# A change to a kernel

A Trainium2 kernel in raw Bass. Each change is traced through the code before it is run; then its result is given, and at the end why.

## The inputs

From the reference program:

~~~python
D_MODEL = 1024
BATCH = 1
SEQ = 256
DEPTH = 2
HEAD_DIM = 64
ROPE_DIM = HEAD_DIM // 4
ROPE_THETA = 500000.0
NORM_EPS = 1e-6
Q_BLOCK = 128
D_FF = 4 * D_MODEL
A_HEADS = 8
A_NOPE = HEAD_DIM - ROPE_DIM
A_KV_RANK = 256
IDX_HEADS = 8
IDX_DIM = 64
TOPK_MAX = 256
B_HEADS = 8
C_HEADS = 16
C_KV_GROUPS = 2
C_HPG = C_HEADS // C_KV_GROUPS
CMP_LEN = 32
CMP_STRIDE = 16
CMP_HIDDEN = 2 * HEAD_DIM
SEL_LEN = 64
SEL_N_MAX = 16
WINDOW = 512
N_BRANCH = 3
FORCE_SCORE = 1e4
AB_WIDTHS = (A_HEADS * HEAD_DIM, A_KV_RANK, ROPE_DIM, IDX_HEADS * IDX_DIM, IDX_DIM, IDX_HEADS,
             B_HEADS * HEAD_DIM, B_HEADS * HEAD_DIM, B_HEADS * HEAD_DIM, B_HEADS)
AB_IN = sum(AB_WIDTHS)
C_WIDTHS = (C_HEADS * HEAD_DIM,) + (C_KV_GROUPS * HEAD_DIM,) * 6 + (C_HEADS * N_BRANCH,)
C_IN = sum(C_WIDTHS)
MIX_WIDTH_AB = (A_HEADS + B_HEADS) * HEAD_DIM
MIX_WIDTH_C = C_HEADS * HEAD_DIM
N_EVEN = (DEPTH + 1) // 2
N_ODD = DEPTH // 2
DEPTH_2 = 1
N_MIXERS = 2
EXPAND = 2
EPS = 1e-6
def setup_inputs(seed=0):
    out = dict(first_inputs(seed))
    for name, value in second_inputs(seed + 1).items():
        if name != "x":
            out[name + "_2"] = value
    return out
def setup_inputs(seed=0):
    import zlib
    import numpy as np
    out = dict(_drawn_inputs(seed))
    spreads = {}
    factors = {'a_kv_norm': 8.0,
     'a_kidx_norm': 3.246,
     'c_b_gate': 4.165,
     'c_pe_k': 21.963,
     'c_pe_v': 8.0,
     'l0_norm_g_2': 3.899,
     'l0_q_norm_g_2': 8.0,
     'l0_k_norm_g_2': 8.0,
     'l0_lam_q1_2': 8.0,
     'l0_lam_k1_2': 8.0,
     'l0_lam_q2_2': 32.544,
     'l0_lam_k2_2': 26.04,
     'l0_head_norm_g_2': 23.799}
    for name, (base, spread) in spreads.items():
        noise = np.random.default_rng([zlib.crc32(name.encode()), seed]).standard_normal(out[name].shape)
        drawn = base * np.exp(spread * noise) if base else spread * noise
        out[name] = __import__('jax').numpy.asarray(drawn.astype(out[name].dtype))
    for name, factor in factors.items():
        out[name] = (out[name] * factor).astype(out[name].dtype)
    return out
~~~

## The kernel

This version passes the check below. Parts that the changes do not touch are left out, as marked.

~~~python
from contextlib import ExitStack
import numpy as np
import concourse.bass as bass
from concourse import mybir
F32 = mybir.dt.float32
F32R = mybir.dt.float32r
ALU = mybir.AluOpType
ACT = mybir.ActivationFunctionType
AX = mybir.AxisListType
P = 128
SEQ = 256
T = SEQ // P
D = 1024
KD = D // P
DFF = 4096
HD = 64
ROPE = 16
HALF = ROPE // 2
SCALE = HD ** -0.5
EPS = 1e-6
NEG = -1e30
PICKED = -3e38
A_HEADS = B_HEADS = IDX_HEADS = 8
KV_RANK = 256
NOPE = HD - ROPE
AB_W = (512, 256, 16, 512, 64, 8, 512, 512, 512, 8)
(AQ, ACKV, AKR, AQI, AKI, AWI, BQ, BK, BV, BF, AB_IN) = np.cumsum((0,) + AB_W).tolist()
N_KEEP = 64
C_HEADS = 16
CG = 2
HPG = C_HEADS // CG
C_W = (1024, 128, 128, 128, 128, 128, 128, 48)
(CQ, CKC, CVC, CKS, CVS, CKW, CVW, CGL, C_IN) = np.cumsum((0,) + C_W).tolist()
CMP_LEN, CMP_STRIDE = 32, 16
N_CMP = (SEQ - CMP_LEN) // CMP_STRIDE + 1
NJ = CMP_LEN // 2
L_HEADS = 16
L_SCALE = SCALE * HD
BRANCH = 2048
VDIM = 128
LAM_0 = 0.8 - 0.6
STEPS = 4
HPS = L_HEADS // STEPS
UW = 1024
RAW = 5
SPLIT = 4
LEAD = 3
GW = 512
U_AB = 0
U_KV = U_AB + 4 * 6
U_ABO = U_KV + 2
U_M0 = U_ABO + 8
FT = DFF // P
U_C = U_M0 + 2 * FT
U_CMP = U_C + 4 * 4
U_CO = U_CMP + 4
U_M1 = U_CO + 8
U_L = U_M1 + 2 * FT
UPS = 20
UNITS = U_L + UPS * STEPS
TPP, PASSES = 10, 3
assert UPS % RAW == UPS % SPLIT == 0 and 2 * TPP == UPS and TPP * PASSES == FT - 2
G_AB, G_KV, G_ABO, G_C, G_CO, G_L = 0, 6, 8, 10, 14, 16
def left(g):
    return g - min(max(g - G_ABO, 0), 2) - min(max(g - G_CO, 0), 2)
H_AB, H_M0, H_C, H_M1, H_F = 4, 8, 12, 16, 18
H_END = H_F + 4 * STEPS
KEYS = P + SEQ
C_ID = 0
C_TRI = C_ID + P
C_CAUS = C_TRI + P
C_DIST = C_CAUS + KEYS
C_COS = C_DIST + KEYS
C_SIN = C_COS + T * HALF
C_CB = C_SIN + T * HALF
C_CM = C_CB + T * N_CMP
C_BM = C_CM + T * N_CMP
C_SEL = C_BM + HPG
C_SLOPE = C_SEL + B_HEADS * P
C_ALL = C_SLOPE + L_HEADS
G_ATTN0, G_MLP0, G_ATTN1, G_MLP1, G_L0, G_KVN = 0, 8, 16, 24, 32, 40
PE_K, PE_V, W2K, W2V = 42, 58, 74, 138
GQ, GK = 202, 203
COL_ALL = 204
R_W = (8, 64, 48, 64, 64, 64, 64, 128, 1024)
# ... lines 86 to 111 left out
    def __init__(self, eng, sem):
        self.eng, self.sem, self.n = eng, sem, 0
    def link(self, *instructions):
        for ins in instructions:
            ins.then_inc(self.sem, 1)
            self.n += 1
        self.eng.wait_ge(self.sem, self.n)
def at(n, i=None, per=0):
    return n if i is None else i * per + n
def program(nc, x, stream, consts_d, cols_d, rows_d, out, stop=6):
    LIMIT = {1: U_M0, 2: U_C, 3: U_M1, 4: U_L, 5: U_L, 6: UNITS}[stop] + LEAD
    H_AT = {1: H_AB, 2: H_M0, 3: H_C, 4: H_M1, 5: H_F, 6: H_END}[stop]
    with ExitStack() as ctx:
        def sb(name, shape, dt=F32):
            return ctx.enter_context(nc.sbuf_tensor(name, shape, dt))
        def sem(name):
            return ctx.enter_context(nc.semaphore(name))
# ... lines 129 to 134 left out
        Y = sb("Y", [P, T, AB_IN])
        QK = sb("QK", [P, 21, SEQ])
# ... lines 137 to 141 left out
        row = sb("row", [P, R_ALL])
        zero = sb("zero", [P, 512], F32R)
        ones = sb("ones", [P, P])
        mhalf = sb("mhalf", [P, 32])
# ... lines 146 to 164 left out
        acc = [ctx.enter_context(nc.psum_tensor(f"acc{i}", [P, 512], F32)) for i in range(4)]
        pair = [ctx.enter_context(nc.psum_tensor(f"pair{i}", [P, 512], F32)) for i in range(2)]
        ptp = ctx.enter_context(nc.psum_tensor("ptp", [P, 512], F32))
        misc = ctx.enter_context(nc.psum_tensor("misc", [P, 512], F32))
# ... lines 169 to 174 left out
        sq_done, rstd_done = sem("sq_done"), sem("rstd_done")
        ev_act, ev_dve = sem("ev_act"), sem("ev_dve")
        z_turned, z_act, z_dve = sem("z_turned"), sem("z_act"), sem("z_dve")
        relu_done, sqr_done = sem("relu_done"), sem("sqr_done")
# ... lines 179 to 182 left out
        c_turned, c_hi, c_lo = sem("c_turned"), sem("c_hi"), sem("c_lo")
        dve_prep, act_prep, pe_prep = sem("dve_prep"), sem("act_prep"), sem("pe_prep")
        q_roped, dve_c2 = sem("q_roped"), sem("dve_c2")
        idx_scored, idx_relu, idx_sum = sem("idx_scored"), sem("idx_relu"), sem("idx_sum")
# ... lines 187 to 199 left out
        TK = ((0, 0, P), (1, P, SEQ))
        def rope_tab(c, heads):
            v = cst[:, c:c + T * HALF].rearrange("p (t d) -> p t d", t=T)
            return v.unsqueeze(2).broadcast_to([P, T, heads, HALF])
        def heads_of(ap, n):
            return ap.rearrange("p t (h d) -> p t h d", h=n)
        def ss(n):
            return st[:, 2 * n:2 * n + 2]
        def rr(n):
            return st[:, 64 + 2 * n:64 + 2 * n + 2]
        N_A0, N_M0, N_A1, N_M1, N_F, N_L = range(6)
        S_CKV, S_KI = 6, 7
        r2 = st[:, 128:130]
        def mm3(out_, ah, al, bh, bl, start, stop_):
            nc.tensor.matmul(out_, ah, bh, start=start, stop=False, skip_group_check=True)
            nc.tensor.matmul(out_, ah, bl, start=False, stop=False, skip_group_check=True)
            return nc.tensor.matmul(out_, al, bh, start=False, stop=stop_, skip_group_check=True)
        def pe_group(pe, g, u0, n, w, k0=0, block_b=None, i=None, free=None):
            for uu in range(n):
                u = u0 + uu
                pe.wait_ge(w_lo, at(u + 1, i, UPS))
                if uu == 0 and free is not None:
                    free()
                elif uu == 0 and g >= 2:
                    pe.wait_ge(ev_act, left(g - 1))
                    pe.wait_ge(ev_dve, left(g - 1))
                if block_b is not None:
                    pe.wait_ge(lo_out, 4 * block_b + uu + 1)
                for kk in range(2):
                    k = k0 + 2 * uu + kk
                    for t in range(T):
                        ts = slice(t * P, (t + 1) * P)
                        ws = slice(kk * GW, kk * GW + w)
                        last = mm3(acc[2 * (g % 2) + t][:, 0:w], xh[:, k, ts], xl[:, k, ts],
                                   wh[:, u % SPLIT, ws], wl[:, u % SPLIT, ws],
                                   uu == 0 and kk == 0, uu == n - 1 and kk == 1)
                last.then_inc(w_used, 1)
        def pe_turn_block(pe, b, src):
            for cc in range(4):
                q = 4 * b + cc
                if q >= 2:
                    pe.wait_ge(lo_out, q - 1)
                for c in range(2):
                    for t in range(T):
                        f = (2 * cc + c) * P
                        last = nc.tensor.transpose(pair[q % 2][:, c * SEQ + t * P:c * SEQ + (t + 1) * P],
                                                   src[:, t, f:f + P], ident)
                last.then_inc(turned, 1)
        def pe_turn_z(pe, z, blocks):
            for c, tiles in enumerate(blocks):
                for t in range(T):
                    last = nc.tensor.transpose(pair[z % 2][:, c * SEQ + t * P:c * SEQ + (t + 1) * P],
                                               tiles[t], ident)
            last.then_inc(z_turned, 1)
        def pe_scores(m, qi, ki, half, keys=None, moff=0):
            b = slice(64 * half, 64 * half + 64)
            for t, k0, nk in TK:
                last = nc.tensor.matmul(pair[m % 2][:, k0:k0 + nk], QK[b, qi, t * P:(t + 1) * P],
                                        QK[b, ki, 0:nk], start=True, stop=keys is None,
                                        skip_group_check=True)
                if keys is not None:
                    last = nc.tensor.matmul(pair[m % 2][:, k0:k0 + nk], keys[0], keys[1][:, 0:nk],
                                            start=False, stop=True, skip_group_check=True)
            last.then_inc(scored, 1)
        def pe_turn_p(src):
            for t, k0, nk in TK:
                for s in range(nk // P):
                    a = k0 + s * P
                    last = nc.tensor.transpose(ptp[:, a:a + P], src[:, a:a + P], ident)
            return last
        def pe_pv(dst, src, v, w):
            for t, k0, nk in TK:
                for s in range(nk // P):
                    a = k0 + s * P
                    last = nc.tensor.matmul(dst[:, t * w:(t + 1) * w], src[:, a:a + P], v(s),
                                            start=s == 0, stop=s == nk // P - 1, skip_group_check=True)
            return last
        def act_split(act, u, i=None):
            if u >= LIMIT:
                return
            act.wait_ge(landed[u % RAW], at(16 * (u // RAW + 1), i, 16 * UPS // RAW))
            if u >= SPLIT:
                act.wait_ge(w_used, at(u - SPLIT + 1, i, UPS))
            nc.scalar.activation(wh[:, u % SPLIT, :], raw[:, u % RAW, :], ACT.Copy).then_inc(w_hi, 1)
        def dve_split(dve, u, i=None):
            if u >= LIMIT:
                return
            dve.wait_ge(w_hi, at(u + 1, i, UPS))
            nc.vector.tensor_tensor(wl[:, u % SPLIT, :], raw[:, u % RAW, :],
                                    wh[:, u % SPLIT, :].bitcast(F32), ALU.subtract).then_inc(w_lo, 1)
# ... lines 290 to 318 left out
        def act_sumsq(act, n):
            for t in range(T):
                last = nc.scalar.activation(o_tok[:, t, :], h[:, t, :], ACT.Square,
                                            accum_out=ss(n)[:, t:t + 1])
            last.then_inc(sq_done, 1)
        def pool_rsqrt(dst, src, width, chain_link):
            chain_link(nc.gpsimd.tensor_scalar(dst, src, 1.0 / width, EPS, ALU.mult, ALU.add))
            return nc.gpsimd.tensor_tensor(dst, dst, mhalf[:, 0:dst.shape[1]], ALU.pow)
        def evac(eng, g, u_end, t, dst, scale, w, i=None, view=None):
            eng.wait_ge(w_used, at(u_end, i, UPS))
            src = acc[2 * (g % 2) + t][:, 0:w]
            if view is not None:
                src = view(src)
            if t == 0:
                nc.scalar.activation(dst, src, ACT.Copy, scale=scale[:, 0:1]).then_inc(ev_act, 1)
            else:
                nc.vector.tensor_scalar(dst, src, scale[:, 1:2], None, ALU.mult).then_inc(ev_dve, 1)
        def rope(eng, chain, ap, heads, tmp, done=None):
            x1, x2 = ap[:, :, :, 0:HALF], ap[:, :, :, HALF:ROPE]
# ... lines 338 to 350 left out
        def tiles_of(src, c0):
            return [src[:, t, c0:c0 + P] for t in range(T)]
        B_QB, B_KB, B_QI, B_KI, B_QA, B_KA = 0, 4, 8, 12, 13, 17
        kid = sb("kid", [P, T, P])
        ab_blocks = ([tiles_of(Y, BQ + P * i) for i in range(4)]
                     + [tiles_of(Y, BK + P * i) for i in range(4)]
                     + [tiles_of(Y, AQI + P * i) for i in range(4)] + [tiles_of(kid, 0)]
                     + [tiles_of(Y, AQ + P * i) for i in range(4)]
                     + [[ka[:, t, 2 * i:2 * i + 2, :].rearrange("p h d -> p (h d)") for t in range(T)]
                        for i in range(4)])
        Z_AB = 0
        NZ_AB = (len(ab_blocks) + 1) // 2
        kcd = ka[:, :, 0:4, :]
        vcd = ka[:, :, 4:8, :]
        B_KC, B_VC, B_Q, B_KS, B_KW = 0, 2, 4, 12, 13
        c_blocks = ([[v[:, t, 2 * g:2 * g + 2, :].rearrange("p a d -> p (a d)") for t in range(T)]
                     for v in (kcd, vcd) for g in range(CG)]
                    + [tiles_of(Y, CQ + P * i) for i in range(HPG)]
                    + [tiles_of(Y, CKS), tiles_of(Y, CKW)])
        Z_C = NZ_AB
        NZ_C = (len(c_blocks) + 1) // 2
        Z_L = Z_C + NZ_C
        def z_out(z, n, dst, scale=None):
            d, s = dst.rearrange("p c s -> p (c s)"), pair[z % 2][:, 0:n * SEQ]
            if z % 2 == 0:
                ins = nc.scalar.activation(d, s, ACT.Copy, scale=1.0 if scale is None else scale)
            elif scale is None:
                ins = nc.vector.tensor_copy(d, s)
            else:
                ins = nc.vector.tensor_scalar(d, s, scale, None, ALU.mult)
            ins.then_inc((z_act, z_dve)[z % 2], 1)
        def z_free(eng, z):
            if z >= 2:
                eng.wait_ge((z_act, z_dve)[z % 2], z // 2)
        cum = sml[:, 0:16].rearrange("p (t h) -> p t h", t=T)
        fl = sml[:, 16:32].rearrange("p (t h) -> p t h", t=T)
        fe = sml[:, 32:48].rearrange("p (t h) -> p t h", t=T)
        lsg = sml[:, 48:64].rearrange("p (t h) -> p t h", t=T)
        wix = sml[:, 64:80].rearrange("p (t h) -> p t h", t=T)
        fm = sml[:, 80:96].rearrange("p (h t) -> p h t", t=T)
        cumt = sb("cumt", [B_HEADS, SEQ])
        gate = sml[:, 96:192]
        vaf = va[:, :, :].rearrange("p t d -> p (t d)")
        xw = vaf[:, 0:2 * NJ * CG * N_CMP]
        xw_h = xh[:, KD:KD + 4, :].rearrange("p c s -> p (c s)")[:, 0:2 * NJ * CG * N_CMP]
        xw_l = xl[:, KD:KD + 4, :].rearrange("p c s -> p (c s)")[:, 0:2 * NJ * CG * N_CMP]
        pc = vaf[:, 0:T * C_HEADS * N_CMP]
        pct = vaf[0:HPG * N_CMP, 512:1024]
        vcb = ka[:, :, :, :].rearrange("p t h d -> p (t h d)")[0:HPG * N_CMP, :]
        kct = sml[:, 310:310 + N_CMP]
        gx, gy, gk = sml[:, 330:390], sml[:, 390:450], sml[:, 450:480]
        gvr = hq[:, :, 0:HPG * N_CMP]
        cmx = sml[:, 480:480 + T * C_HEADS]
        sl4, qss, qrs = sml[:, 200:204], sml[:, 208:240], sml[:, 240:272]
        neg_lam, hn = sml[:, 303:304], sml[:, 512:512 + VDIM]
        def o_ss(hd):
            return sml[:, 272 + 2 * hd:274 + 2 * hd]
        def o_rs(hd):
            return sml[:, 280 + 2 * hd:282 + 2 * hd]
        def tab(hd):
            return va[:, hd % 2, 0:KEYS]
        def wt(hd):
            return (work, abias)[hd % 2]
        block = ctx.enter_context(nc.Block())
        def phase(n):
            return n <= stop
        def map_of(m):
            if m < 8:
                return (B_QB + m // 2, B_KB + m // 2, m % 2,
                        lambda s: Y[:, s, BV + HD * m:BV + HD * (m + 1)])
            if m < 16:
                i = m - 8
                return B_QA + i // 2, B_KA + i // 2, i % 2, lambda s: va[:, s, HD * i:HD * (i + 1)]
            i, br, g = (m - 16) // 4, (m - 16) // 2 % 2, m % 2
            v0 = (CVS, CVW)[br] + HD * g
            return B_Q + i, (B_KS, B_KW)[br], g, lambda s: Y[:, s, v0:v0 + HD]
        AB_MAPS, C_MAPS = range(0, 16), range(16, 48)
        @block.sync
        def _(sp):
            for t in range(T):
                nc.sync.dma_start(h[:, t, :], x[t]).then_inc(x_in, 16)
            def load(r, u):
                nc.sync.dma_start(raw[:, r, :], stream[u]).then_inc(landed[r], 16)
            for r in range(RAW):
                load(r, r)
            with sp.Fori(0, LIMIT // RAW - 1) as lap:
                for r in range(RAW):
                    sp.wait_ge(w_lo, lap * RAW + (r + 1))
                    load(r, lap * RAW + (r + RAW))
            for u in range(LIMIT // RAW * RAW, LIMIT):
                sp.wait_ge(w_lo, u - RAW + 1)
                load(u % RAW, u)
            sp.wait_ge(h_done, H_AT)
            for t in range(T):
                nc.sync.dma_start(out[t], h[:, t, :]).then_inc(stored, 16)
            sp.wait_ge(stored, 16 * T)
        @block.tensor
        def _(pe):
            mm = nc.tensor.matmul
            def blocks(z0, blks, js, ready):
                for j in js:
                    ready(j)
                    z_free(pe, z0 + j)
                    pe_turn_z(pe, z0 + j, blks[2 * j:2 * j + 2])
            def maps(ms, extra=None):
                n0, n1 = ms[0], ms[-1] + 1
                for m in range(n0, n1 + 2):
                    if m < n1:
                        qi, ki, half, _ = map_of(m)
                        if m >= 2:
                            pe.wait_ge(masked, m - 1)
                        pe_scores(m, qi, ki, half, extra(m) if extra else None)
                    if n0 < m <= n1:
                        pe.wait_ge(exped, m)
                        pe.wait_ge(p_out, m - 1)
                        pe_turn_p(pr[:, (m - 1) % 2, :]).then_inc(p_turned, 1)
                    if m >= n0 + 2:
                        j = m - 2
                        pe.wait_ge(p_out, j + 1)
                        if j >= 2:
                            pe.wait_ge(o_out, j - 1)
                        pe_pv(acc[2 + j % 2], pt[:, j % 2, :], map_of(j)[3],
                              HD).then_inc(pv_done, 1)
            def mlp(f0, u0, b):
                for k in range(4):
                    mm(acc[k][:, :], zero[0:1, 0:P], zero[0:1, :], start=True, stop=False,
                       skip_group_check=True)
                def up(f, u, i=None):
                    pe.wait_ge(w_lo, at(u + 1, i, UPS))
                    if f0 + f >= 2:
                        pe.wait_ge(relu_done, at(f0 + f - 1, i, TPP))
                    for k in range(KD):
                        if f == 0 and k % 2 == 0:
                            pe.wait_ge(lo_out, 4 * b + k // 2 + 1)
                        ks = slice(k * P, (k + 1) * P)
                        last = mm3((ptp, misc)[f % 2][:, 0:SEQ], wh[:, u % SPLIT, ks], wl[:, u % SPLIT, ks],
                                   xh[:, k, :], xl[:, k, :], k == 0, k == KD - 1)
                    last.then_inc(w_used, 1)
                def down(f, u, i=None):
                    pe.wait_ge(w_lo, at(u + 1, i, UPS))
                    pe.wait_ge(hid_lo, at(f0 + f + 1, i, TPP))
                    for t in range(T):
                        ts = slice(t * P, (t + 1) * P)
                        for half in range(2):
                            ws = slice(half * 512, (half + 1) * 512)
                            last = mm3(acc[2 * t + half][:, :], hh[:, f % 2, ts], hl[:, f % 2, ts],
                                       wh[:, u % SPLIT, ws], wl[:, u % SPLIT, ws], False, f == FT - 1)
                    last.then_inc(w_used, 1)
                up(0, u0)
                up(1, u0 + 1)
                with pe.Fori(0, PASSES) as i:
                    for f in range(TPP):
                        up(f + 2, u0 + 2 + 2 * f, i)
                        down(f, u0 + 3 + 2 * f, i)
                down(FT - 2, u0 + 2 * FT - 2)
                down(FT - 1, u0 + 2 * FT - 1)
            pe.wait_ge(x_in, 32)
            pe.wait_ge(c_in, 48)
            pe_turn_block(pe, 0, h)
            for g in range(6):
                pe_group(pe, G_AB + g, U_AB + 4 * g, 4, min(GW, AB_IN - g * GW),
                         block_b=0 if g == 0 else None)
            pe.wait_ge(ev_act, left(G_KV))
            pe.wait_ge(ev_dve, left(G_KV))
            for c in range(2):
                for t in range(T):
                    f = ACKV + c * P
                    last = nc.tensor.transpose(ptp[:, c * SEQ + t * P:c * SEQ + (t + 1) * P],
                                               Y[:, t, f:f + P], ident)
            last.then_inc(c_turned, 1)
            blocks(Z_AB, ab_blocks, range(0, 4), lambda j: None)
            pe.wait_ge(dve_prep, 2)
            pe.wait_ge(pool_const, 1)
            mm(misc[:, 0:8], tri, lsg[:, 0, :], start=True, stop=True, skip_group_check=True)
            mm(misc[:, 8:16], tri, lsg[:, 1, :], start=True, stop=False, skip_group_check=True)
            mm(misc[:, 8:16], ones[:, :], lsg[:, 0, :], start=False, stop=True, skip_group_check=True)
            mm(misc[0:8, 256:384], lsg[:, 0, :], tri, start=True, stop=True, skip_group_check=True)
            mm(misc[0:8, 384:512], lsg[:, 0, :], ones[:, :], start=True, stop=False, skip_group_check=True)
            mm(misc[0:8, 384:512], lsg[:, 1, :], tri, start=False, stop=True,
               skip_group_check=True).then_inc(pe_prep, 1)
            pe.wait_ge(c_lo, 1)
            pe_group(pe, G_KV, U_KV, 1, A_HEADS * NOPE, k0=KD)
            pe_group(pe, G_KV + 1, U_KV + 1, 1, 512, k0=KD)
            def ab_ready(j):
                if j == 4:
                    pe.wait_ge(roped, 2)
                if j == 6:
                    pe.wait_ge(dve_prep, 3)
                    pe.wait_ge(q_roped, 2)
                if j == 8:
                    pe.wait_ge(ev_act, left(G_KV + 2))
                    pe.wait_ge(ev_dve, left(G_KV + 2))
                    pe.wait_ge(roped, 4)
            blocks(Z_AB, ab_blocks, range(4, NZ_AB), ab_ready)
            pe.wait_ge(z_act, (Z_C + 1) // 2)
            pe.wait_ge(z_dve, Z_C // 2)
            for y in range(IDX_HEADS):
                if y >= 2:
                    pe.wait_ge(idx_relu, y - 1)
                b = slice(64 * (y % 2), 64 * (y % 2) + 64)
                for t, k0, nk in TK:
                    last = mm(pair[y % 2][:, k0:k0 + nk], QK[b, B_QI + y // 2, t * P:(t + 1) * P],
                              QK[b, B_KI, 0:nk], start=True, stop=True, skip_group_check=True)
                last.then_inc(idx_scored, 1)
            pe.wait_ge(idx_relu, IDX_HEADS)
            pe.wait_ge(dve_prep, 4)
            def forget(m):
                s = C_SEL + m * P
                return (cst[0:B_HEADS, s:s + P], cumt) if m < 8 else None
            maps(AB_MAPS, forget)
            pe.wait_ge(o_out, 16)
            pe_turn_block(pe, 1, o_tok)
            for g in range(2):
                pe_group(pe, G_ABO + g, U_ABO + 4 * g, 4, GW, block_b=1 if g == 0 else None)
            if stop >= 2:
                pe.wait_ge(h_done, H_AB)
                pe_turn_block(pe, 2, h)
                mlp(0, U_M0, 2)
            if stop >= 3:
                pe.wait_ge(h_done, H_M0)
                pe_turn_block(pe, 3, h)
                for g in range(4):
                    pe_group(pe, G_C + g, U_C + 4 * g, 4, min(GW, C_IN - g * GW),
                             block_b=3 if g == 0 else None)
                pe.wait_ge(roped, 8)
                pe.wait_ge(q_roped, 4)
                blocks(Z_C, c_blocks, range(NZ_C), lambda j: None)
                for kv in range(2):
                    for uu in range(2):
                        u = U_CMP + 2 * kv + uu
                        pe.wait_ge(w_lo, u + 1)
                        if kv == 0 and uu == 0:
                            pe.wait_ge(dve_prep, 6)
                        for j in range(8):
                            ws = slice(j * P, (j + 1) * P)
                            c0 = (kv * NJ + uu * 8 + j) * CG * N_CMP
                            cs = slice(c0, c0 + CG * N_CMP)
                            last = mm3(misc[:, kv * 30:kv * 30 + 30], wh[:, u % SPLIT, ws],
                                       wl[:, u % SPLIT, ws], xw_h[:, cs], xw_l[:, cs],
                                       uu == 0 and j == 0, uu == 1 and j == 7)
                        last.then_inc(w_used, 1)
                pe.wait_ge(dve_prep, 7)
                for g in range(CG):
                    gs = slice(g * N_CMP, (g + 1) * N_CMP)
                    mm(misc[64 * g:64 * g + 64, 64:64 + N_CMP], col[:, W2K:W2K + HD], gk[:, gs],
                       start=True, stop=True, skip_group_check=True)
                    last = mm(misc[0:HPG * N_CMP, 128 + 64 * g:192 + 64 * g], gvr[:, g, :],
                              col[:, W2V:W2V + HD], start=True, stop=True, skip_group_check=True)
                last.then_inc(pe_prep, 1)
                pe.wait_ge(dve_prep, 8)
                pe.wait_ge(z_act, (Z_L + 1) // 2)
                pe.wait_ge(z_dve, Z_L // 2)
                for t in range(T):
                    for g in range(CG):
                        for i in range(HPG):
                            c0 = (t * HPG + i) * N_CMP
                            last = mm((ptp, pair[1])[g][:, c0:c0 + N_CMP],
                                      QK[64 * g:64 * g + 64, B_Q + i, t * P:(t + 1) * P],
                                      kct[64 * g:64 * g + 64, :], start=True, stop=True,
                                      skip_group_check=True)
                last.then_inc(pe_prep, 1)
                pe.wait_ge(dve_prep, 9)
                for t in range(T):
                    for g in range(CG):
                        c0 = (t * CG + g) * HPG * N_CMP
                        last = nc.tensor.transpose(pair[0][0:HPG * N_CMP, (t * CG + g) * P:(t * CG + g + 1) * P],
                                                   pc[:, c0:c0 + HPG * N_CMP], ident)
                last.then_inc(pe_prep, 1)
                pe.wait_ge(dve_prep, 10)
                pe.wait_ge(ev_act, left(G_CO))
                pe.wait_ge(ev_dve, left(G_CO))
                for t in range(T):
                    for g in range(CG):
                        k = t * CG + g
                        last = mm(acc[k][:, :], pct[:, k * P:(k + 1) * P], vcb[:, g * 512:(g + 1) * 512],
                                  start=True, stop=True, skip_group_check=True)
                last.then_inc(pe_prep, 1)
                maps(C_MAPS)
                pe.wait_ge(o_out, 48)
                pe_turn_block(pe, 4, o_tok)
                for g in range(2):
                    pe_group(pe, G_CO + g, U_CO + 4 * g, 4, GW, block_b=4 if g == 0 else None)
            if stop >= 4:
                pe.wait_ge(h_done, H_C)
                pe_turn_block(pe, 5, h)
                mlp(FT, U_M1, 5)
            if stop >= 6:
                pe.wait_ge(h_done, H_F)
                pe_turn_block(pe, 6, h)
                E0 = left(G_L)
                with pe.Fori(0, STEPS) as i:
                    for j in range(4):
                        def free(j=j):
                            if j < 2:
                                pe.wait_ge(h_done, i * 4 + (H_F - 4 + 2 * (j + 1)))
                            else:
                                pe.wait_ge(ev_act, i * 4 + (E0 + j - 1))
                                pe.wait_ge(ev_dve, i * 4 + (E0 + j - 1))
                        pe_group(pe, G_L + j, U_L + 4 * j, 4, GW, i=i, free=free,
                                 block_b=6 if j == 0 else None)
                    pe.wait_ge(l_m1, i + 1)
                    for j in range(4):
                        if j < 2:
                            pe.wait_ge(l_ol, i * 2 + (2))
                        else:
                            pe.wait_ge((z_act, z_dve)[j % 2], i * 2 + (Z_L + j) // 2)
                        src = (j // 2) * GW + (j % 2) * 2 * P
                        pe_turn_z(pe, Z_L + j, [tiles_of(Y, src), tiles_of(Y, src + P)])
                    pe.wait_ge(z_act, i * 2 + (Z_L // 2 + 2))
                    pe.wait_ge(z_dve, i * 2 + (Z_L // 2 + 2))
                    for s in range(HPS + 2):
                        if s < HPS:
                            for a in range(2):
                                m = 48 + 2 * s + a
                                pe.wait_ge(masked, i * 8 + (m - 1))
                                pe_scores(m, s, 4 + s, a)
                        if 1 <= s <= HPS:
                            hd = s - 1
                            pe.wait_ge(l_w, i * HPS + (HPS + hd + 1))
                            pe.wait_ge(l_wo, i * HPS + (HPS + hd))
                            pe_turn_p(wt(hd)).then_inc(l_wt, 1)
                        if s >= 2:
                            hd = s - 2
                            pe.wait_ge(l_wo, i * HPS + (HPS + hd + 1))
                            if hd >= 2:
                                pe.wait_ge(l_o, i * HPS + (HPS + hd - 1))
                            elif hd == 0:
                                pe.wait_ge(ev_act, i * 4 + (E0 + 4))
                                pe.wait_ge(ev_dve, i * 4 + (E0 + 4))
                            v0 = 2 * GW + VDIM * hd
                            pe_pv(acc[2 + hd % 2], pt[:, hd % 2, :],
                                  lambda c: Y[:, c, v0:v0 + VDIM], VDIM).then_inc(l_pv, 1)
                    pe.wait_ge(l_o, i * HPS + (HPS + HPS))
                    for cc in range(2):
                        for c in range(2):
                            for t in range(T):
                                f = (2 * cc + c) * P
                                last = nc.tensor.transpose(
                                    pair[cc][:, c * SEQ + t * P:c * SEQ + (t + 1) * P],
                                    o_tok[:, t, f:f + P], ident)
                        last.then_inc(l_ot, 1)
                    pe.wait_ge(l_ol, i * 2 + (2 + 2))
                    for j in range(2):
                        def free(j=j):
                            pe.wait_ge(ev_act, i * 4 + (E0 + j + 3))
                            pe.wait_ge(ev_dve, i * 4 + (E0 + j + 3))
                        pe_group(pe, G_L + j, U_L + 16 + 2 * j, 2, GW, k0=KD, i=i, free=free)
        @block.scalar
        def _(act):
            s_ = nc.scalar
            for d, src in ((cst, consts_d), (col, cols_d), (row, rows_d)):
                s_.dma_start(d[:, :], src).then_inc(c_in, 16)
            def split(u, i=None):
                act_split(act, u, i)
            def group(g, u0, n, dst, scale, w, view=None, i=None):
                for uu in range(n):
                    split(u0 + uu + LEAD, i)
                evac(act, g, u0 + n, 0, dst, scale, w, i, view)
            def maps(ms):
                for m in ms:
                    act.wait_ge(negated, m + 1)
                    if m >= 2:
                        act.wait_ge(p_turned, m - 1)
                    for t, k0, nk in TK:
                        last = s_.activation(pr[:, m % 2, k0:k0 + nk], sm[:, m % 2, k0:k0 + nk], ACT.Exp,
                                             bias=nb[:, m, t:t + 1], scale=SCALE,
                                             accum_out=su[:, m, t:t + 1])
                    last.then_inc(exped, 1)
            def mlp(f0, u0):
                def relu(f, u_end, i=None):
                    act.wait_ge(w_used, at(u_end, i, UPS))
                    if f0 + f >= 2:
                        act.wait_ge(sqr_done, at(f0 + f - 1, i, TPP))
                    s_.activation(hr[:, f % 2, :], (ptp, misc)[f % 2][:, 0:SEQ], ACT.Relu).then_inc(relu_done, 1)
                def high(f, u_free, i=None):
                    act.wait_ge(sqr_done, at(f0 + f + 1, i, TPP))
                    act.wait_ge(w_used, at(u_free, i, UPS))
                    s_.activation(hh[:, f % 2, :], hq[:, f % 2, :], ACT.Copy).then_inc(hid_hi, 1)
                split(u0 + LEAD)
                split(u0 + 1 + LEAD)
                relu(0, u0 + 1)
                relu(1, u0 + 2)
                high(0, u0)
                with act.Fori(0, PASSES) as i:
                    for f in range(TPP):
                        u = u0 + 2 + 2 * f
                        split(u + LEAD, i)
                        split(u + 1 + LEAD, i)
                        relu(f + 2, u + 1, i)
                        high(f + 1, u, i)
                u = u0 + 2 * FT - 2
                split(u + LEAD)
                high(FT - 1, u)
                split(u + 1 + LEAD)
            for u in range(LEAD):
                split(u)
            act.wait_ge(c_in, 48)
            act_turn_block(act, 0, G_ATTN0)
            act.wait_ge(x_in, 32)
            act_sumsq(act, N_A0)
            for g in range(6):
                w = min(GW, AB_IN - g * GW)
                if g == 0:
                    for uu in range(4):
                        split(uu + LEAD)
                    act.wait_ge(rstd_done, 1)
                    evac(act, 0, 4, 0, Y[:, 0, 0:w], rr(N_A0), w)
                else:
                    group(g, 4 * g, 4, Y[:, 0, g * GW:g * GW + w], rr(N_A0), w)
            act.wait_ge(ev_act, left(G_KV))
            act.wait_ge(ev_dve, left(G_KV))
            for t in range(T):
                s_.activation(hr[:, t, 0:KV_RANK], Y[:, t, ACKV:ACKV + KV_RANK], ACT.Square,
                              accum_out=ss(S_CKV)[:, t:t + 1])
            for t in range(T):
                last = s_.activation(sm[:, t, 0:HD], Y[:, t, AKI:AKI + HD], ACT.Square,
                                     accum_out=ss(S_KI)[:, t:t + 1])
# ... lines 768 to 775 left out
            act.wait_ge(act_c, 1)
            s_.activation(fe, fe, ACT.Ln, bias=1.0).then_inc(act_prep, 1)
            for z in (0, 2):
                act.wait_ge(z_turned, z + 1)
# ... lines 780 to 801 left out
            if stop >= 3:
# ... lines 803 to 813 left out
                act.wait_ge(dve_prep, 5)
                s_.activation(gate, gate, ACT.Tanh, scale=0.5).then_inc(act_prep, 1)
                for z in range(Z_C + Z_C % 2, Z_L, 2):
                    j = 2 * (z - Z_C)
                    act.wait_ge(z_turned, z + 1)
                    z_out(z, 2, QK[:, j:j + 2, :])
                act.wait_ge(dve_c2, 1)
                s_.activation(xw_h[:, :], xw[:, :], ACT.Copy).then_inc(act_prep, 1)
                for uu in range(4):
                    split(U_CMP + uu + LEAD)
                act.wait_ge(dve_c2, 2)
                s_.activation(gy, gy, ACT.Tanh, scale=0.7978845608028654).then_inc(act_prep, 1)
                act.wait_ge(dve_c2, 3)
                s_.activation(pc[:, :], pc[:, :], ACT.Exp, scale=SCALE).then_inc(act_prep, 1)
                act.wait_ge(pe_prep, 5)
                for g in range(CG):
                    last = s_.activation(o_tok[:, 0, g * 512:(g + 1) * 512], acc[g][:, :], ACT.Copy)
                last.then_inc(act_prep, 1)
                maps(C_MAPS)
                act_turn_block(act, 4)
# ... lines 834 to 842 left out
            if stop >= 6:
# ... lines 844 to 848 left out
                with act.Fori(0, STEPS) as i:
                    for j in range(4):
                        if j == 0:
                            act.wait_ge(l_o, i * HPS + (HPS))
                        group(G_L + j, U_L + 4 * j, 4, Y[:, 0, j * GW:(j + 1) * GW], rr(N_L), GW, i=i)
                    act.wait_ge(ev_dve, i * 4 + left(G_L) + 4)
                    act.wait_ge(ev_act, i * 4 + left(G_L) + 4)
                    act.wait_ge(l_ss, i + 1)
                    act.wait_ge(l_ol, i * 2 + (2))
# ... lines 858 to 862 left out
                    for s in range(HPS + 3):
                        if s >= 3:
                            hd = s - 3
                            act.wait_ge(l_pv, i * HPS + (hd + 1))
                            for t in range(T):
                                o0 = t * VDIM
                                last = s_.activation(hr[:, hd % 2, o0:o0 + VDIM], acc[2 + hd % 2][:, o0:o0 + VDIM], ACT.Square,
                                                     accum_out=o_ss(hd)[:, t:t + 1])
                            last.then_inc(l_os, 1)
# ... lines 872 to 888 left out
        def _(pool):
# ... lines 890 to 894 left out
            g.memset(eps[:, 1:2], EPS * VDIM)
            g.memset(zero[:].bitcast(F32), 0.0).then_inc(pool_const, 1)
            pool.wait_ge(pool_const, 1)
            def residual_rstd(n, count):
                pool.wait_ge(sq_done, count)
                pool_rsqrt(rr(n), ss(n), D, pc_.link).then_inc(rstd_done, 1)
            def mlp_rstd(n, count):
                pool.wait_ge(sq_done, count)
                pc_.link(pool_rsqrt(rr(n), ss(n), D, pc_.link))
                g.tensor_tensor(r2, rr(n), rr(n), ALU.mult).then_inc(rstd_done, 1)
            def mlp(f0):
                def square(f, i=None):
                    pool.wait_ge(relu_done, at(f0 + f + 1, i, TPP))
                    if f0 + f >= 2:
                        pool.wait_ge(hid_lo, at(f0 + f - 1, i, TPP))
                    g.tensor_tensor(hq[:, f % 2, :], hr[:, f % 2, :], hr[:, f % 2, :],
                                    ALU.mult).then_inc(sqr_done, 1)
                square(0)
                square(1)
                with pool.Fori(0, PASSES) as i:
                    for f in range(TPP):
                        square(f + 2, i)
            residual_rstd(N_A0, 1)
            pool.wait_ge(c_in, 48)
            pool.wait_ge(ev_act, left(G_KV))
            pool.wait_ge(ev_dve, left(G_KV))
            tmp = hq[:, :, :].rearrange("p a s -> p (a s)")
            rope(g, pc_, heads_of(Y[:, :, AQI:AQI + 512], 8), 8, tmp, roped)
# ... lines 923 to 933 left out
            if stop >= 3:
                residual_rstd(N_A1, 3)
                pool.wait_ge(ev_act, left(G_CO))
                pool.wait_ge(ev_dve, left(G_CO))
                tmp = hq[:, 0, :]
                for c0 in (CKC, CKS, CKW):
# ... lines 940 to 950 left out
            if stop >= 6:
                residual_rstd(N_L, 6)
                with pool.Fori(0, STEPS) as i:
                    qk = Y[:, :, 0:2 * GW]
                    pool.wait_ge(ev_act, i * 4 + (left(G_L) + 2))
                    pool.wait_ge(ev_dve, i * 4 + (left(G_L) + 2))
                    pool.wait_ge(l_ol, i * 2 + (2))
                    g.tensor_tensor(o_tok[:, :, :], qk, qk, ALU.mult).then_inc(l_sq, 1)
# ... lines 959 to 971 left out
                    def table(hd):
                        g.tensor_tensor(tab(hd), dist, sl4[:, hd:hd + 1].broadcast_to([P, KEYS]),
                                        ALU.mult).then_inc(l_tab, 1)
# ... lines 975 to 997 left out
        def _(dve):
            v_ = nc.vector
            ch = Chain(dve, dve_c)
            def split(u, i=None):
                dve_split(dve, u, i)
            def group(g, u0, n, dst, scale, w, view=None, i=None):
                for uu in range(n):
                    split(u0 + uu + LEAD, i)
                evac(dve, g, u0 + n, 1, dst, scale, w, i, view)
            def residual_group(g, u0, n, half, i=None):
                for uu in range(n):
                    split(u0 + uu + LEAD, i)
                dve.wait_ge(w_used, at(u0 + n, i, UPS))
                for t in range(T):
                    hs = h[:, t, half * 512:(half + 1) * 512]
                    v_.tensor_tensor(hs, acc[2 * (g % 2) + t][:, :], hs, ALU.add).then_inc(h_done, 1)
            def mask_max(m, bias, cq=None, i=None):
                dve.wait_ge(scored, at(m + 1, i, 8))
# ... lines 1016 to 1031 left out
            def p_evac(m):
                dve.wait_ge(p_turned, m + 1)
                if m >= 2:
                    dve.wait_ge(pv_done, m - 1)
                v_.tensor_copy(pt[:, m % 2, :], ptp[:, 0:KEYS]).then_inc(p_out, 1)
            def o_evac(m):
                dve.wait_ge(pv_done, m + 1)
                ch.link(v_.reciprocal(rs[:, m, :], su[:, m, :]))
                src = acc[2 + m % 2][:, 0:P].rearrange("p (t d) -> p t d", t=T)
                if m < 16:
                    c0 = HD * (m + 8 if m < 8 else m - 8)
# ... lines 1043 to 1056 left out
            def maps(ms, bias, cq=None, between=None):
                n0, n1 = ms[0], ms[-1] + 1
                for m in range(n0, n1 + 2):
                    if m < n1:
                        mask_max(m, bias(m), cq(m) if cq else None)
                    if between:
                        between(m)
                    if n0 < m <= n1:
                        p_evac(m - 1)
                    if m >= n0 + 2:
                        o_evac(m - 2)
            def mlp(f0, u0):
                def low(f, i=None):
                    dve.wait_ge(hid_hi, at(f0 + f + 1, i, TPP))
                    v_.tensor_tensor(hl[:, f % 2, :], hq[:, f % 2, :], hh[:, f % 2, :].bitcast(F32),
                                     ALU.subtract).then_inc(hid_lo, 1)
# ... lines 1073 to 1086 left out
                for t in range(T):
                    for half in range(2):
                        hs = h[:, t, half * 512:(half + 1) * 512]
                        v_.scalar_tensor_tensor(out=hs, in0=acc[2 * t + half][:, :], scalar=r2[:, t:t + 1],
                                                in1=hs, op0=ALU.mult, op1=ALU.add).then_inc(h_done, 1)
            for u in range(LEAD):
# ... lines 1093 to 1095 left out
            for g in range(6):
# ... lines 1097 to 1101 left out
                evac(dve, g, 4 * g + 4, 1, Y[:, 1, g * GW:g * GW + w], rr(N_A0), w)
            dve.wait_ge(ev_act, left(G_KV))
            dve.wait_ge(ev_dve, left(G_KV))
            ch.link(v_.tensor_tensor(fl, Y[:, :, BF:BF + 8],
                                     row[:, R_BF:R_BF + 8].unsqueeze(1).broadcast_to([P, T, 8]), ALU.add))
# ... lines 1107 to 1115 left out
            last.then_inc(c_lo, 1)
            dve.wait_ge(act_prep, 1)
            v_.scalar_tensor_tensor(out=lsg, in0=fl, scalar=0.0, in1=fe, op0=ALU.min,
                                    op1=ALU.subtract).then_inc(dve_prep, 1)
# ... lines 1120 to 1152 left out
            def top8():
                ch.link(*[v_.max(m8[:, t, :], work[:, k0:k0 + nk]) for t, k0, nk in TK])
                ch.link(*[v_.match_replace(work[:, k0:k0 + nk], m8[:, t, :], work[:, k0:k0 + nk], PICKED)
                          for t, k0, nk in TK])
            def between(m):
                if m < N_KEEP // 8:
                    top8()
                if m == N_KEEP // 8 - 1:
                    ch.link(v_.tensor_scalar(abias[:, :], work[:, :], PICKED / 2, NEG, ALU.is_gt, ALU.mult))
                    ch.link(v_.tensor_tensor(abias[:, :], abias[:, :], caus, ALU.add))
# ... lines 1163 to 1170 left out
            if stop >= 3:
                dve_turn_block(dve, 3, G_ATTN1)
                for g in range(4):
# ... lines 1174 to 1178 left out
                    evac(dve, G_C + g, U_C + 4 * g + 4, 1, Y[:, 1, g * GW:g * GW + w], rr(N_A1), w)
                dve.wait_ge(ev_act, left(G_CO))
                dve.wait_ge(ev_dve, left(G_CO))
                rope(v_, ch, heads_of(Y[:, :, CQ:CQ + 1024], 16), 16, o_tok[:, 0, :], q_roped)
                g3 = gate.rearrange("p (t c) -> p t c", t=T)
# ... lines 1184 to 1186 left out
                for z in range(Z_C + 1 - Z_C % 2, Z_L, 2):
                    j = 2 * (z - Z_C)
                    dve.wait_ge(z_turned, z + 1)
                    z_out(z, 2, QK[:, j:j + 2, :])
                dve.wait_ge(act_prep, 2)
                ch.link(v_.tensor_scalar(gate, gate, 0.5, 0.5, ALU.mult, ALU.add))
                dve.wait_ge(z_act, (Z_L + 1) // 2)
# ... lines 1194 to 1207 left out
                last.then_inc(dve_c2, 1)
                dve.wait_ge(act_prep, 3)
                v_.tensor_tensor(xw_l[:, :], xw[:, :], xw_h[:, :].bitcast(F32), ALU.subtract).then_inc(dve_prep, 1)
                for uu in range(4):
# ... lines 1212 to 1216 left out
                v_.tensor_tensor(gy, gy, gx, ALU.mult).then_inc(dve_c2, 1)
                dve.wait_ge(act_prep, 4)
                ch.link(v_.scalar_tensor_tensor(out=gy, in0=gy, scalar=1.0, in1=gx, op0=ALU.add, op1=ALU.mult))
                ch.link(v_.tensor_scalar(gk, gy[:, 0:30], 0.5, None, ALU.mult))
# ... lines 1221 to 1235 left out
                NH = C_HEADS
# ... lines 1237 to 1246 left out
                v_.tensor_tensor(pcall, pcall, cmx.unsqueeze(2).broadcast_to([P, T * NH, N_CMP]),
                                 ALU.subtract).then_inc(dve_c2, 1)
                dve.wait_ge(act_prep, 5)
                ch.link(*[v_.tensor_tensor(pc4[t], pc4[t], cst[:, C_CM + t * N_CMP:C_CM + (t + 1) * N_CMP]
                                           .unsqueeze(1).broadcast_to([P, NH, N_CMP]), ALU.mult)
# ... lines 1252 to 1261 left out
                dve.wait_ge(pe_prep, 5)
                ch.link(*[v_.tensor_copy(o_tok[:, 1, g * 512:(g + 1) * 512], acc[2 + g][:, :])
                          for g in range(CG)])
                dve.wait_ge(act_prep, 6)
                maps(C_MAPS, lambda m: caus)
                dve_turn_block(dve, 4)
# ... lines 1268 to 1278 left out
            if stop >= 6:
# ... lines 1280 to 1291 left out
                with dve.Fori(0, STEPS) as i:
# ... lines 1293 to 1311 left out
                    for s in range(HPS + 3):
# ... lines 1313 to 1330 left out
                        if s >= 3:
                            hd = s - 3
                            dve.wait_ge(l_or, i * HPS + (hd + 1))
                            for t in range(T):
                                o0 = t * VDIM
                                last = v_.scalar_tensor_tensor(
                                    out=o_tok[:, t, hd * VDIM:(hd + 1) * VDIM], in0=acc[2 + hd % 2][:, o0:o0 + VDIM],
                                    scalar=o_rs(hd)[:, t:t + 1], in1=zs[:, t, hd * VDIM:(hd + 1) * VDIM],
                                    op0=ALU.mult, op1=ALU.mult)
# ... lines 1340 to 1358 left out
    def columns(w, c0, c1):
        g = np.zeros((w.shape[0], GW), np.float32)
        g[:, :c1 - c0] = w[:, c0:c1]
        return g.reshape(-1, 2, P, GW).transpose(0, 2, 1, 3).reshape(-1, P, UW)
    def projection(w):
        n = w.shape[1]
        return [columns(w, c, min(c + GW, n)) for c in range(0, n, GW)]
    def mlp(w1, w2):
        up = w1.reshape(KD, P, FT, P).transpose(2, 1, 0, 3).reshape(FT, 1, P, UW)
        down = w2.reshape(FT, 1, P, UW)
        out = [up[0], up[1]]
        for f in range(FT - 2):
            out += [up[f + 2], down[f]]
        return out + [down[FT - 2], down[FT - 1]]
    def compress(w):
        return [w.reshape(2, NJ // 2, P, P).transpose(0, 2, 1, 3).reshape(2, P, UW)]
# ... lines 1375 to 1383 left out
def kernel(**inputs):
# ... lines 1385 to 1391 left out
    def chunks(v):
        return v.reshape(-1, P).T
    cols = [chunks(a["attn_norm"][0]), chunks(a["mlp_norm"][0]), chunks(a["attn_norm"][1]),
# ... lines 1395 to 1397 left out
            np.tile(a["l0_q_norm_g_2"], 2)[:, None], np.tile(a["l0_k_norm_g_2"], 2)[:, None]]
# ... lines 1399 to 1406 left out
    args = [nc.dram_tensor(n, v.shape, F32, kind="ExternalInput").ap() for n, v in arrays.items()]
    out = nc.dram_tensor("out", (T, P, D), F32, kind="ExternalOutput").ap()
# ... lines 1409 to 1412 left out
~~~

## The check

Each version is built for the chip and then run in the instruction-level simulator with its race detector on. The run must end, and the outputs must be finite and agree with the reference within bounds. A version can fail by a data race, a semaphore race, a deadlock, NaN or inf, wrong values, a read of memory that it has not written, or a refusal by the build. The simulator fills memory that was never written with NaN and refuses most reads of bytes that still belong to an earlier tile.

## Change 1, to the kernel above

~~~diff
--- before.py
+++ after.py
@@ -452,6 +452,9 @@
                     ready(j)
                     z_free(pe, z0 + j)
                     pe_turn_z(pe, z0 + j, blks[2 * j:2 * j + 2])
+            def keep_clock(n):
+                for _ in range(n):
+                    mm(acc[0][:, :], zero[:, 0:P], zero[:, :], start=True, stop=True, skip_group_check=True)
             def maps(ms, extra=None):
                 n0, n1 = ms[0], ms[-1] + 1
                 for m in range(n0, n1 + 2):
@@ -460,6 +463,7 @@
                         if m >= 2:
                             pe.wait_ge(masked, m - 1)
                         pe_scores(m, qi, ki, half, extra(m) if extra else None)
+                    keep_clock(2)
                     if n0 < m <= n1:
                         pe.wait_ge(exped, m)
                         pe.wait_ge(p_out, m - 1)
@@ -664,6 +668,7 @@
                                 m = 48 + 2 * s + a
                                 pe.wait_ge(masked, i * 8 + (m - 1))
                                 pe_scores(m, s, 4 + s, a)
+                        keep_clock(8)
                         if 1 <= s <= HPS:
                             hd = s - 1
                             pe.wait_ge(l_w, i * HPS + (HPS + hd + 1))
~~~

### Trace

1. Hunks in order.
   - Hunk 1 defines `keep_clock(n)`: n matmuls of `zero[:, 0:P]` by `zero[:, :]` into all 512 columns of `acc[0]` (one 2 KiB bank, four quadrants), `start=True, stop=True`. It has no wait and no increment.
   - Hunk 2 calls `keep_clock(2)` in PE `maps`, between `pe_scores` and the `exped` wait, on every trip: m = 0..17 for AB and m = 16..49 for C.
   - Hunk 3 calls `keep_clock(8)` in the last layer at s = 0..5, before the `l_w` wait.

2. Operands. `zero` is `[P, 512]` F32R, filled by `g.memset(zero[:].bitcast(F32), 0.0).then_inc(pool_const, 1)`. PE meets `pe.wait_ge(pool_const, 1)` before the forget-gate matmuls, ahead of every new call. The shape is K=128, M=128, N=512. The output is fp32 and fills exactly one bank, within the Trainium skill's PSUM limit of one bank per matmul. Existing code already uses `zero[0:1, 0:P]` as a stationary operand, and all 128 rows are written by the memset. Operands are closed.

3. AB call, m=0: is a reader of `acc[0]` still open? The last groups are g=6 (`acc[0]`, `acc[1]`) and g=7 (`acc[2]`, `acc[3]`). `ab_blocks` has 4+4+4+1+4+4 = 21 entries, so NZ_AB = 11, and `range(4, 11)` contains j=8. There PE waits `ev_act` and `ev_dve` at `left(8)` = 8 - 0 - 0 = 8, which covers both evacuations. During maps the PV results use `acc[2 + j % 2]`, scores use `pair`, and turned probabilities use `ptp`. Middle trip m=8 and last trip m=17 touch no other user of `acc[0]`. The AB calls are closed by the `left(G_KV + 2)` waits.

4. After AB, `pe_group` with g=8 writes `acc[0]` with its first matmul at start=True. Matmuls complete in program order per the Trainium skill's TensorE page, and start clears the bits of the bank, so zeros left there do no harm.

5. C call, m=16. The lines just before it write `acc[k]` for k = 0..3, then `last.then_inc(pe_prep, 1)`. Counting `pe_prep`: forget gate 1, compressed keys/values 2, compressed scores 3, transposes 4, this group 5. ACT has `act.wait_ge(pe_prep, 5)` and then copies `acc[g][:, :]` for g = 0, 1 into `o_tok[:, 0, ...]`, followed by `act_prep`. So the ACT read of `acc[0]` begins only after PE has issued and finished this group.

6. What holds PE between that increment and `keep_clock(2)`? In `maps(C_MAPS)`, n0 = 16, and the first trip runs `pe.wait_ge(masked, m - 1)`, i.e. 15. AB maps already brought `masked` to 16; the count is cumulative, as the last layer's first wait of m - 1 = 47 with m = 48 agrees. The wait passes at once. `pe_scores(16, ...)` writes `pair[0]` with no further wait, as `extra` is None. Then `keep_clock(2)` writes `acc[0]`. It stands ahead of the `exped` wait in the trip, so no `exped` wait of the C maps comes before it.

7. Is some later wait early enough? At m=17 `masked` must be 16, again already met, so two more writes follow. Only after them comes `pe.wait_ge(exped, 17)`, which depends on ACT maps after its copy. That wait protected the former first accumulator write, `pe_pv(acc[2])` at m=18. DVE similarly waits `act_prep` 6 before its C maps, but that does not reach PE in time. Thus the ACT copy of `acc[0]` and four PE writes to the same bank have no edge between them. Short score matmuls run in between, but duration is not an order. The Trainium skill's PSUM page also says TensorE writing while ScalarE reads one bank and quadrant raises a collision; all four quadrants are involved here. If a zero write lands first, attention output is lost as well.

8. Last layer. Group 18 (j=2) leaves `acc[0]`, read by ACT. ACT waits `ev_act` and `ev_dve` at i*4+16 after its groups, and PE waits `z_act` at i*2+(Z_L // 2 + 2) before s=0. The ACT z_out lines there are left out, so this rests on their usual place after those printed waits. PV uses `acc[2]`, `acc[3]`. The tail group g=16 restarts `acc[0]`, and the next trip's j=0 group waits `h_done` at i*4+16 (14 + 2). No second fault shows here.

9. Other outcomes. No new wait exists, so no cycle arises; no new count exists, so no semaphore race; zeros cannot produce NaN. Wrong values may follow from step 7, but the unordered pair exists on every schedule and comes first. The forecast is a data race in `acc[0]` between `keep_clock` at the start of the C maps and ACT's copy of the compressed-branch output.

Verdict before the run: it fails with a data race (chance of passing: 4 in 100).

### Result

The version failed with a data race.

~~~text
PsumBankConflict: PSUM bank conflict (core 0): Activation READ(acc0) and the earlier PE WRITE(acc0) both use PSUM bank 0, partitions 0-31, and nothing orders them: the earlier instruction is PE instruction #2244 and engine Activation is only synchronized with PE instructions through #2236.
Prior Instruction I-2007 :  PE Matmult out=[dt.float32@acc0_set:[[512, 128], [1, 512]]] in=[dt.float32r@zero_set:[[512, 128], [1, 512]], dt.float32r@zero_set:[[512, 128], [1, 128]]] start_tensor_calc=True stop_tensor_calc=True tile_size=(128, 128) tile_position=(0, 0) 
Current Instruction I-4338 : ACT Activation wait:S[pe_prep]>=5 out=[dt.float32@o_tok_set:[[2048, 128], [1, 512]]] in=[dt.float32@acc0_set:[[512, 128], [1, 512]], 0, 1, 0] func=ActivationFunctionType.Copy 
~~~

## Trying a fix

Steps 5 to 7 found this: the PE WRITE(acc0), PE #2244, is a C-map `keep_clock` matmul. The Activation READ(acc0) is ACT's copy to `o_tok` after `pe_prep` 5, synchronized through PE #2236 only. PE needs the copy's completion, `act_prep` 6, before `maps(C_MAPS)`.

~~~diff
--- before.py
+++ after.py
@@ -630,4 +630,5 @@
                                   start=True, stop=True, skip_group_check=True)
                 last.then_inc(pe_prep, 1)
+                pe.wait_ge(act_prep, 6)
                 maps(C_MAPS)
                 pe.wait_ge(o_out, 48)
~~~

The sixth `act_prep` increment sits on ACT's last copy from `acc[g]`, so every later `keep_clock` write follows both reads. ACT's printed increments count to 6: Ln, gate Tanh, `xw_h`, `gy`, Exp, copy. The copy needs only `pe_prep` 5, already posted, so no cycle arises. The main risk is the last layer, where the order of `acc[0]` rests partly on left-out ACT lines; the AB maps are covered by evacuation waits. Chance of passing: 91 in 100.

The patched version passed the check.

The run confirms the forecast: the wait closes the race and brings no deadlock, though no chip ran the patched version. It cures the fault and keeps every filler matmul. It gives up an overlap: the scores of m=16 and 17 write only `pair`, yet now wait for the copy. The forecast's doubt about the last layer rested on left-out ACT lines, and the check found no fault there.

## Why change 1 failed

The rule, from the PSUM page that step 7 cites, is that accesses by two engines to one bank and quadrant need an order.

The kernel before the change has the same copy, but there PE's next write to `acc[0]` is the G_CO group, after `exped` and `o_out` waits that follow the copy.

By that page a chip could be harmed too: if the accesses overlap, the collision raises an error and mostly spoils the read.

The trace in hindsight. The forecast was right, and steps 5 to 7 decided it. Their counts hold: `pe_prep` reaches 5 at the group that fills the four banks, and `masked` is 16 against waits of 15 and 16. Steps 3 and 4 also recount correctly, with NZ_AB = 11 and left(8) = 8.

Step 8 rested on left-out ACT lines between the `ev_act` wait and the head loop. Its printed numbers hold: i*4+16 for the ACT waits and for `h_done`. The first message says nothing about that place, but the patched version keeps `keep_clock(8)` there with no added wait and passes, which bears the step out as far as the check reaches. The lost attention output foreseen in step 7 was not shown, since the check stopped at the race.

To carry over. When filler matmuls are added to a PSUM bank that seems idle, find the last access to that bank by another engine, read or write, before each call site, and check that the filler is ordered after it, directly or through other waits; a guard that stands only before a later write is too late. Check also that the next access by another engine is ordered after the filler.
